# A change to a kernel

A Trainium2 kernel in Tile. Each change is traced through the code before it is run; then its result is given, and at the end why.

## The inputs

From the reference program:

~~~python
D_MODEL = 1024
BATCH = 1
SEQ = 256
DEPTH = 1
D_MIX = D_MODEL
D_LRU = D_MIX // 2
D_ATTN = D_MIX - D_LRU
N_LRU_BLOCKS = 8
LRU_BLOCK = D_LRU // N_LRU_BLOCKS
CONV_WIDTH = 4
LRU_C = 8.0
N_HEADS = 8
HEAD_DIM = D_ATTN // N_HEADS
MOBA_BLOCK = 256
MOBA_TOPK = 3
Q_CHUNK = 32
REL_BUCKETS = 32
REL_MAX_DIST = 128
N_GROUPS = 4
EXPERTS_PER_GROUP = 8
N_EXPERTS = N_GROUPS * EXPERTS_PER_GROUP
EXPERT_TOPK = 2
D_EXPERT = 256
MOE_ROWS = 128
LN_EPS = 1e-5
DEEPNORM_ALPHA = (2.0 * DEPTH) ** 0.25
DEEPNORM_BETA = (8.0 * DEPTH) ** -0.25
N_MOD = 6
D_IN_PROJ = 2 * D_LRU + 3 * D_ATTN
kernel_name = 'hymba_rglru_moba_hmoe_deepnorm_layer'
~~~

The reference program's inputs, by name, type and shape:

~~~text
x: float32 [1, 256, 1024]
c: float32 [1, 1024]
w_ada: float32 [1, 1024, 6144]
b_ada: float32 [1, 6144]
w_in: float32 [1, 1024, 2560]
conv_w: float32 [1, 4, 512]
conv_b: float32 [1, 512]
w_gate_a: float32 [1, 8, 64, 64]
b_gate_a: float32 [1, 8, 64]
w_gate_x: float32 [1, 8, 64, 64]
b_gate_x: float32 [1, 8, 64]
lru_lambda: float32 [1, 512]
rel_bias: float32 [32, 8]
norm_lru_g: float32 [1, 512]
norm_attn_g: float32 [1, 512]
w_out: float32 [1, 1024, 1024]
ln1_g: float32 [1, 1024]
ln1_b: float32 [1, 1024]
w_router_group: float32 [1, 1024, 4]
b_router_group: float32 [1, 4]
w_router_expert: float32 [1, 1024, 32]
b_router_expert: float32 [1, 32]
w1: float32 [1, 32, 1024, 256]
w3: float32 [1, 32, 1024, 256]
w2: float32 [1, 32, 256, 1024]
ln2_g: float32 [1, 1024]
ln2_b: float32 [1, 1024]
~~~

## The kernel

This version passes the check below. Parts that the changes do not touch are left out, as marked.

~~~python
import math
from contextlib import ExitStack
import numpy as np
import concourse.bass as bass
import concourse.tile as tile
from concourse import mybir
from concourse._compat import with_exitstack
F32 = mybir.dt.float32
F32R = mybir.dt.float32r
BF = mybir.dt.bfloat16
I32 = mybir.dt.int32
U32 = mybir.dt.uint32
AF = mybir.ActivationFunctionType
OP = mybir.AluOpType
AX = mybir.AxisListType
PSUM = bass.MemoryType.PSUM
DRAM = bass.MemoryType.DRAM
S, D = 256, 1024
H, DH = 8, 64
NE, DE = 32, 256
KD = D // 128
EPS = 1e-5
ALPHA = 2.0 ** 0.25
LRU_C = 8.0
# ... lines 25 to 27 left out
NS, RS = 4, 9
# ... lines 29 to 37 left out
        self.cols, self.at, self.n = [], {}, 0
# ... lines 39 to 42 left out
        self.at[name] = (self.n, a.shape[1])
# ... lines 44 to 57 left out
def shape_constants(k):
# ... lines 59 to 70 left out
    k.put("flim", np.tile([FO[c] + FW[c] * FN[c] for c in range(3)], (128, 1)))
    at = [(c, FO[c] + FW[c] * j) for c in range(3) for j in range(FN[c])]
# ... lines 73 to 75 left out
    k.put("feid", t)
    k.put("fcls", m.reshape(128, -1))
    k.put("fiota", np.tile(512 * (p // 32 + 1) + p % 32, (128, 1)))
def pack_inputs(i):
    a = Pack()
    a.put("c", i["c"].reshape(128, KD))
    a.put("ident", np.eye(128))
    a.put("bcol", i["b_ada"].reshape(48, 128).T)
    p = np.arange(128)
    a.put("iota", np.tile(p, (128, 1)))
    a.put("slot", p[:, None] + 128 * (np.arange(NU) - UA)[None, :])
# ... lines 87 to 94 left out
    a.put("lcol", np.concatenate([i["ln1_g"].reshape(128, KD), i["ln1_b"].reshape(128, KD)], 1))
# ... lines 96 to 111 left out
    rb = np.concatenate([i["rel_bias"], np.full((1, H), NEG, np.float32)], 0)
    rb = np.ascontiguousarray(np.concatenate([buckets(), rb], 1).astype(np.float32))
    return a, b, wg, rb, np.ascontiguousarray(ln)
PAR = {"cw": 0, "cb": 16, "ba": 20, "bx": 24, "lam": 28, "gl": 32, "ga": 36}
# ... lines 116 to 123 left out
def layer(ctx: ExitStack, tc: tile.TileContext, at_a, at_b, x, w_ada, b_ada, w_in, w_out, w1, w3, w2,
          pack_a, pack_b, w_gate, rb, ln, out, dbg=None):
    nc = tc.nc
    te, ve, se, ge, sy = nc.tensor, nc.vector, nc.scalar, nc.gpsimd, nc.sync
    dbg = dbg or {}
    def dump(name, ap):
        if name in dbg:
            sy.dma_start(dbg[name], ap)
    cst = ctx.enter_context(tc.tile_pool(name="cst", bufs=1))
    drm = ctx.enter_context(tc.tile_pool(name="drm", bufs=1, space=DRAM))
    ctx.enter_context(tc.manual_schedule())
    psc = ctx.enter_context(ExitStack())
    psa = psc.enter_context(tc.tile_pool(name="psa", bufs=1, space=PSUM, reuse_waits="tile"))
    psp = psc.enter_context(tc.tile_pool(name="psp", bufs=3, space=PSUM, reuse_waits="tile"))
    psx_ = ctx.enter_context(ExitStack())
    psx = psx_.enter_context(tc.tile_pool(name="psx", bufs=4, space=PSUM, side="right", reuse_waits="tile"))
    chain = ctx.enter_context(ExitStack())
    tmp = chain.enter_context(tc.tile_pool(name="tmp", bufs=2, side="right", reuse_waits="tile"))
    ch = chain.enter_context(tc.tile_pool(name="ch", bufs=1, side="right", reuse_waits="tile"))
    rowp = ctx.enter_context(tc.tile_pool(name="rowp", bufs=1, reuse_waits="tile"))
    xa = rowp.tile([128, 2048], F32, name="xa")
    xb_ = rowp.tile([128, 2048], F32, name="xb")
    mox = ctx.enter_context(tc.tile_pool(name="mox", bufs=1))
    front = ctx.enter_context(ExitStack())
    misc = front.enter_context(tc.tile_pool(name="mis", bufs=1, reuse_waits="tile")).tile([128, 4096], F32, name="misc")
    early = ctx.enter_context(ExitStack())
    split_pool = early.enter_context(tc.tile_pool(name="spl", bufs=1, reuse_waits="tile"))
    ul = split_pool.tile([128, 2, KD, 256], F32R, name="ul")
    arena = cst.tile([128, 24576], F32, name="arena")
    X = arena[:, 20480:24576]
    def slot(i):
        return arena[:, i * 4096:(i + 1) * 4096]
    def t4(i):
        return X[:, i * 1024:(i + 1) * 1024].rearrange("p (a b) -> p a b", a=4)
    turn = [0]
    def bank(pool=None):
        turn[0] += 1
        return (pool or (psx, psp)[turn[0] % 2]).tile([128, 512], F32, name="b")
    def abank():
        return psa.tile([128, 512], F32, name="a")
    xt = ch.tile([128, 2, D], F32, name="xt")
# ... lines 165 to 168 left out
    def A(name):
        o, w = at_a[name]
        return pka[:, o:o + w]
    def K(name, rows=128):
        o, w = at_b[name]
        return pkb[:rows, o:o + w]
    def P(name, m, n=1):
        o = at_a["par"][0] + PAR[name] + m
        return pka[:, o:o + n]
    ada = w_ada[0].rearrange("(p k) n -> p k n", k=KD)
    win = w_in[0].rearrange("(k p) n -> p k n", p=128)
    wov = w_out[0].rearrange("(k p) n -> p k n", p=128)
    def load(s, src):
        n, w = src.shape[1:]
        t = (slot(s) if isinstance(s, int) else s).rearrange("p (k n) -> p k n", k=n)
        for h in range(2):
            q = slice(h * n // 2, (h + 1) * n // 2)
            sy.dma_start(t[:, q], src[:, q])
        return t
    def load_vec(v, q, s):
        return load(s, ada[:, 4 * q:4 * q + 4, v * D:(v + 1) * D])
    def load_ada(g, q, s):
        return load(s, ada[:, 2 * q:2 * q + 2, g * 2048:(g + 1) * 2048])
    def load_win(j, s):
        return load(s, win[:, :, j * 512:(j + 1) * 512])
    def load_wo(j, s):
        return load(s, wov[:, 4 * j:4 * j + 4])
    se.dma_start(pka, pack_a)
    rbt = misc[:NB + 1, 3072:3464]
    sy.dma_start(xt[:, 0], x[0, 0:128])
    se.dma_start(rbt, rb)
# ... lines 200 to 208 stand in the diff
    negh = cst.tile([128, 2], F32, name="negh")
    ve.memset(negh, -0.5)
    ones32 = ch.tile([128, 32], F32, name="ones32")
    ve.memset(ones32, 1.0)
    avg = ch.tile([128, 1], F32, name="avg")
    ve.memset(avg, 1.0 / (32 * 512))
    inv32 = ch.tile([128, 1], F32, name="inv32")
    ve.memset(inv32, 1.0 / 32)
    onesf = ch.tile([128, 128], F32, name="onesf")
    ge.memset(onesf, 1.0)
    oneb = ch.tile([128, 128], BF, name="oneb")
    ge.memset(oneb, 1.0)
# ... lines 221 to 235 stand in the diff
    ve.tensor_mul(sil, sil, A("c"))
    cd = ch.tile([128, KD, 32], F32, name="cd")
    ve.tensor_copy(cd, sil[:, :, None].to_broadcast([128, KD, 32]))
    sel4 = ident[:, 0:128:32]
    pv = bank(psp)
    te.matmul(pv[:H, :384], rbt[:, 384:392], rbt[:, 0:384], start=True, stop=True)
# ... lines 242 to 287 stand in the diff
            for j in range(4):
                te.matmul(pa[32 * j:32 * j + 32, 0:256], cd[:, k], V1[v, k // 4][:, k % 4, j * 256:(j + 1) * 256],
# ... lines 290 to 302 stand in the diff
    def ahead(n):
        while len(split) < min(n, len(units)):
            w, k, scale = units[len(split)]
            t = split_pool.tile([128, 2, 512], F32R, name="w", bufs=4)
            if scale is None:
                se.activation(t[:, 0], w[:, k], AF.Copy)
                ve.tensor_sub(t[:, 1], w[:, k], t[:, 0])
            else:
                se.activation(t[:, 0], w[:, k], AF.Copy, scale=scale[:, k:k + 1])
                ve.scalar_tensor_tensor(t[:, 1], w[:, k], scale[:, k:k + 1], t[:, 0], op0=OP.mult, op1=OP.subtract)
            split.append(t)
# ... lines 314 to 325 stand in the diff
            if after:
# ... lines 327 to 333 stand in the diff
    p = vec_cols(0)
    ahead(9)
    W["q"] = load_win(2, 3)
    sy.dma_start(wgt, w_gate)
    ge.memset(brows[:, 0], 0.0)
    sy.dma_start(brows[0:128:32, 0], b_ada[4:8])
    AD[1, 0] = load_ada(1, 0, 1)
    ve.tensor_add(mod1[:, 0], p, A("bcol")[:, 0:8])
    shd = misc[:, 3072:3328].rearrange("p (k n) -> p k n", k=KD)
    ve.tensor_copy(shd, mod1[:, 0, :, None].to_broadcast([128, KD, 32]))
    def u_part(k):
        se.activation(ul[:, 0, k], nT[:, k], AF.Identity, scale=mod1[:, 1, k:k + 1], bias=mod1[:, 0, k:k + 1])
        (ge if k % 2 else ve).tensor_scalar(nT[:, k], nT[:, k], mod1[:, 1, k:k + 1], mod1[:, 0, k:k + 1], op0=OP.mult,
                                            op1=OP.add)
        ve.tensor_sub(ul[:, 1, k], nT[:, k], ul[:, 0, k])
    u_part(0)
    u_part(1)
    pb = bank(psx)
    for k in range(KD):
        j = k % 4
        te.matmul(pb[32 * j:32 * j + 32], shd[:, k], W["x"][:, k], start=(k < 4), stop=(k >= 4), skip_group_check=True,
                  tile_position=(0, 32 * j))
    W["k"] = load_win(3, 2)
    sy.dma_start(T, bass.AP(tensor=vrd.tensor, offset=vrd.offset, ap=[[1, 128], [384, H], [1, 256]]))
# ... lines 358 to 361 left out
    def shift(m):
        se.activation(xl[:, m], half(px, m), AF.Identity, bias=xb[:, m:m + 1])
    def conv(m):
        se.activation(xc[:, m], xl[:, m], AF.Identity, scale=P("cw", 12 + m), bias=P("cb", m))
        for j in range(1, 4):
            ve.scalar_tensor_tensor(xc[:, m, j:], xl[:, m, :S - j], P("cw", (3 - j) * 4 + m), xc[:, m, j:],
                                    op0=OP.mult, op1=OP.add)
    def after_y(k):
# ... lines 370 to 373 left out
        elif k == 2:
            pb2 = bank(psp)
# ... lines 376 to 378 left out
        elif k < 7 and k > 2:
# ... lines 380 to 382 left out
    rows_of(W["q"])
    py = proj_T(8, psx, after_y)
    W["v"] = load_win(4, 0)
    gy = nx[:, 1].rearrange("p (m t) -> p m t", m=4)
# ... lines 387 to 389 left out
    ge.tensor_copy(trib, K("before"))
    prior = misc[:, 1792:1857]
    over = misc[:NE, 3456:3520].rearrange("p (a b) -> p a b", a=2)
    def compare_priors():
        row, col = prior[:, :NE], prior[:NE, 2 * NE:]
        ve.tensor_add(row, A("prow")[:, :NE], A("prow")[:, NE:])
        ve.tensor_add(col, A("pcol")[:NE, 0:1], A("pcol")[:NE, 1:2])
        ve.tensor_scalar(over[:, 0], row[:NE], col, None, op0=OP.is_lt)
        ve.scalar_tensor_tensor(over[:, 1], row[:NE], col, K("before")[:NE, :NE], op0=OP.is_equal, op1=OP.mult)
        ve.tensor_add(over[:, 0], over[:, 0], over[:, 1])
    def rank_priors():
        p = bank(psx)
        te.matmul(p[:, :NE], onesf[:NE], over[:, 0], start=True, stop=True)
        ve.tensor_copy(prior[:, NE:2 * NE], p[:, :NE])
    def early_experts():
        row, rank = prior[:, :NE], prior[:, NE:2 * NE]
        ve.tensor_scalar(stat, rank, RS - 0.5, 32.0, op0=OP.is_gt, op1=OP.mult)
        ve.scalar_tensor_tensor(stat, rank, RS + NS - 0.5, stat, op0=OP.is_lt, op1=OP.mult)
        ve.tensor_scalar(e32, rank, 32.0, -32.0 * RS - 128.0 * UA, op0=OP.mult, op1=OP.add)
        ve.tensor_scalar(row, rank, 0.5, 64.0, op0=OP.is_lt, op1=OP.mult)
        ve.tensor_add(cap, stat, row)
        ve.tensor_scalar(row, rank, 1.5, 64.0, op0=OP.is_lt, op1=OP.mult)
        ve.tensor_add(cap, cap, row)
        ve.scalar_tensor_tensor(row, rank, float(NS + 1), row, op0=OP.add, op1=OP.mult)
        ve.tensor_scalar(v512, rank, 2.0, 2.0 * (1 - RS), op0=OP.mult, op1=OP.add)
        ve.tensor_mul(v512, v512, stat)
        ve.tensor_add(v512, v512, row)
        ve.tensor_scalar(v512, v512, 8.0, None, op0=OP.mult)
        ve.tensor_scalar(sel[:, 3], cap, -1.0, None, op0=OP.mult)
        ve.tensor_copy(dat[:, :, 0], K("foff"))
        eid = ch.tile([128, NS + 2], F32, name="eids")
        for j in range(NS + 2):
            ve.scalar_tensor_tensor(row, rank, float(RS + j if j < NS else j - NS), K("e"), op0=OP.is_equal, op1=OP.mult,
                                    accum_out=eid[:, j:j + 1])
        ve.tensor_scalar(eos, eid, 128.0, None, op0=OP.mult)
# ... lines 425 to 430 left out
    eos = ch.tile([128, NS + 2], I32, name="eos")
    dat = ch.tile([128, 3, NE + 1], F32, name="dat")
    def ada_mm(g, q, pt):
        for k in range(2):
            for j in range(4):
                te.matmul(pt[32 * j:32 * j + 32], cd[:, 2 * q + k], AD[g, q][:, k, j * 512:(j + 1) * 512],
                          start=(q == 0 and k == 0), stop=(q == 3 and k == 1), skip_group_check=True, tile_position=(0, 32 * j))
# ... lines 438 to 441 left out
    def vec_mm(v, q, pt):
        o = (v - 4) * 256
        for k in range(4):
            for j in range(4):
                te.matmul(pt[32 * j:32 * j + 32, o:o + 256], cd[:, 4 * q + k], V1[v, q][:, k, j * 256:(j + 1) * 256],
                          start=(q + k == 0), stop=(v == 4 and q == 1 and k == 3), skip_group_check=True,
                          tile_position=(0, 32 * j))
    def vec_rows(v, pt):
        o = (v - 4) * 256
        r = misc[:, 1536:1792] if v == 4 else tmp.tile([128, 256], F32, name="row", bufs=1)
# ... lines 452 to 458 left out
    def after_q(k):
        if k == 0:
            conv(3)
        elif k == 1:
            compare_priors()
        elif k == 3:
            pg = [[], []]
            for m in range(4):
                for g in range(2):
                    if m % 2 == 0:
                        pg[g].append(bank(psx))
                    te.matmul(half(pg[g], m), wg[:, m, g], xc[:, m], start=True, stop=True)
            for m in range(4):
                se.activation(tha[:, m], half(pg[0], m), AF.Tanh, scale=0.5, bias=hb[:, m:m + 1])
                se.activation(thx[:, m], half(pg[1], m), AF.Tanh, scale=0.5, bias=hb[:, 4 + m:5 + m])
        elif k == 5:
            exps(0)
            exps(1)
        elif k == 6:
# ... lines 478 to 480 left out
        elif k == 7:
            rank_priors()
    def exps(m):
        se.activation(av[:, m], tha[:, m], AF.Exp, scale=cs[:, 0, m:m + 1], bias=cs[:, 0, m:m + 1])
    def tanhs(m):
        se.activation(tv[:, m], tha[:, m], AF.Tanh, scale=cs[:, 1, m:m + 1], bias=cs[:, 1, m:m + 1])
    def after_k(k):
# ... lines 488 to 490 left out
        elif k == 1:
            tanhs(1)
            tanhs(2)
        elif k == 2:
            tanhs(3)
            ve.scalar_tensor_tensor(a2, a2, 1.0, tv, op0=OP.add, op1=OP.mult)
        elif k == 3:
            se.activation(a2, a2, AF.Sqrt, scale=0.25)
        elif k == 4:
            ve.tensor_mul(thx, thx, a2)
        elif k == 5:
            for m in range(4):
                ve.tensor_tensor_scan(hs[:, m], av[:, m], thx[:, m], 0.0, op0=OP.mult, op1=OP.add)
        elif k == 7:
            ve.tensor_mul(hs, hs, gy)
    def mod2_out(rows, i):
        t = drm.tile(list(rows.shape), F32, name=f"mod2d{i}")
        sy.dma_start(t, rows)
        return t
    def mod2_in(t, i):
        sy.dma_start(mod2p[:, i], t.rearrange("a n -> (a n)").rearrange("(p k) -> p k", k=KD))
# ... lines 512 to 520 left out
    se.activation(qh[0], pq[0], AF.Copy, scale=DH ** -0.5)
    ve.tensor_scalar(qh[1], pq[1], DH ** -0.5, None, op0=OP.mult)
    ada_mm(1, 1, pa1)
    V1[4, 0] = load_vec(4, 0, 4)
# ... lines 525 to 533 left out
    V1[4, 1] = load_vec(4, 1, 3)
# ... lines 535 to 544 left out
    def scores_mm(i, b, pools=(None, None)):
        n, w = (2, 256) if i else (4, 128)
        for o in range(2):
            SC[i, b + o] = bank(pools[o])
        for c in range(n):
            for o in range(2):
                h = heads(i, b + o)[c]
                m, r = h // 2, (h % 2) * 64
                te.matmul(SC[i, b + o].rearrange("p (a b) -> p a b", a=n)[:, c], qT[r:r + 64, m, i * 128:(i + 1) * 128],
                          kT[r:r + 64, m, 256 - w:256], start=True, stop=True, tile_position=(r, 0))
    def scores(i, b):
# ... lines 556 to 558 left out
        s = tmp.tile([128, 512], F32, name="s")
        z = tmp.tile([128, 12], F32, name="z")
# ... lines 561 to 563 left out
        ve.tensor_reduce(z[:, 0:n], s3, axis=AX.X, op=OP.max, negate=True)
        for c in range(n):
            se.activation(s3[:, c], s3[:, c], AF.Exp, bias=z[:, c:c + 1], accum_out=z[:, 4 + c:5 + c])
    turns = [0]
    def norm(i, b):
        s3, z = AT[i, b]
        n, w = s3.shape[1:]
        ve.reciprocal(z[:, 8:8 + n], z[:, 4:4 + n])
        at = turns[0] % 2 * 512
# ... lines 573 to 576 left out
    def pt(i, b):
        sn, at = AT[i, b]
        n, w = sn.shape[1:]
        p = bank()
# ... lines 581 to 587 left out
    def pv_mm(i, g):
        n = 2 if i else 4
        p = bank()
        for c in range(n):
            for j in range(4 // n):
                for s in range(2):
                    h = heads(i, 2 * g + s)[c]
                    te.matmul(p[s * 64:s * 64 + 64, c * 128:c * 128 + 128], V[:, j, h * 64:(h + 1) * 64],
                              AT[i, 2 * g + s][:, (j * n + c) * 128:(j * n + c) * 128 + 128], start=(j == 0),
                              stop=(j == 4 // n - 1), skip_group_check=True, tile_position=(0, 64 * s))
        m0, o = 2 * g, i * 128
        q = p[:, 0:n * 128].rearrange("p (m t) -> p m t", m=n)
        se.activation(sqa[:, m0:m0 + n, o:o + 128], q, AF.Square)
        for m in range(n):
            se.activation(mT[:, 4 + m0 + m, o:o + 128], q[:, m], AF.Copy, scale=P("ga", m0 + m))
    V = xb_[:, 0:1024].rearrange("p (i d) -> p i d", i=2)
    sqa = t4(3)
    pvv = [bank(psp) for _ in range(2)]
    def v_part(k):
        ahead(32 + k + 4)
        t = split[32 + k]
        for i in range(2):
            for wa, ua in parts3:
                te.matmul(pvv[i], ul[:, ua, k, i * 128:(i + 1) * 128], t[:, wa], start=(k + wa + ua == 0),
                          stop=(k == KD - 1 and wa == 1))
    def rms_rows(sq, pool=None):
        w = sq.shape[2]
        p = bank(pool)
        for m in range(4):
            te.matmul(p[32 * m:32 * m + 32, :w], ones32, sq[:, m], start=True, stop=True, skip_group_check=True,
                      tile_position=(0, 32 * m))
        row = tmp.tile([128, 256], F32, name="row", bufs=1)[:, :w]
        se.activation(row, p[:, :w], AF.Copy)
        return row
    def rms_cols(row, r, pool=None):
        n = r.shape[1]
        p2 = bank(pool)
        for i in range(n):
            te.matmul(p2[:, i:i + 1], row[:, i * 128:(i + 1) * 128], avg, start=True, stop=True)
        rstd_of(r, p2[:, :n])
    def wo_mm(i, h, part, pool=None):
        p = bank(pool)
# ... lines 630 to 634 left out
    def base(i, h):
        p = wo_mm(i, h, 0)
        sl = slice(h * 512, (h + 1) * 512)
        t = tmp.tile([128, 512], F32, name="s")
        ve.scalar_tensor_tensor(t, p, rl[:, i:i + 1], g1b[:, sl], op0=OP.mult, op1=OP.mult)
        ve.scalar_tensor_tensor(xt[:, i, sl], xt[:, i, sl], ALPHA, t, op0=OP.mult, op1=OP.add)
    g1b = xb_[:, 1024:2048]
    for h in range(2):
        ge.partition_broadcast(g1b[:, h * 512:(h + 1) * 512], rows1[32 * h:32 * h + 1])
    rl = ch.tile([128, 2], F32, name="rl")
    ra = ch.tile([128, 2], F32, name="ra")
# ... lines 646 to 648 left out
    scores_mm(0, 0, (psx, psx))
# ... lines 650 to 652 left out
    row = rms_rows(sqt, psx)
    ahead(40)
# ... lines 655 to 657 left out
    V1[5, 0] = load_vec(5, 0, 0)
    rms_cols(row, rl, psx)
    for k in range(5, KD):
# ... lines 661 to 664 left out
    late = ctx.enter_context(tc.tile_pool(name="lat", bufs=1, reuse_waits="tile"))
    last = late.tile([128, 4096], F32, name="last")
    V1[5, 1] = load_vec(5, 1, last)
    merge = ctx.enter_context(ExitStack())
    merge_pool = merge.enter_context(tc.tile_pool(name="mrg", bufs=1, reuse_waits="tile"))
    mT = merge_pool.tile([128, 8, 256], F32, name="mT")
    lnb = merge_pool.tile([128, 2, D], F32, name="lnb")
    for m in range(4):
        ve.tensor_scalar(mT[:, m], hs[:, m], P("gl", m), None, op0=OP.mult)
    sy.dma_start(lnb.rearrange("p i d -> p (i d)"), bass.AP(tensor=ln.tensor, offset=ln.offset, ap=[[0, 128], [1, 2 * D]]))
    pa2 = abank()
    ex = {"w1": w1[0].rearrange("e (p k) f -> (e p) (k f)", k=KD), "w3": w3[0].rearrange("e (p k) f -> (e p) (k f)", k=KD),
          "w2": w2[0].rearrange("e (p k) f -> (e p) (k f)", k=2)}
    srows = []
    def load_static(e, part):
# ... lines 680 to 682 left out
        src = ex[("w1", "w3", "w2")[part]][bass.ds(srows[e], 128)]
        sy.dma_start(place[e][1] if part == 2 else place[e][0][:, part * 2048:(part + 1) * 2048], src)
    w2_at = [arena[:, o:o + 2048] for o in (8192, 10240, 4096, 6144, 20480, 22528)]
    place = [(slot(4), w2_at[0]), (slot(3), w2_at[1]), (slot(0), w2_at[2]), (last, w2_at[3]), (misc, w2_at[4])]
# ... lines 687 to 689 left out
    wr = K("wr").rearrange("p (k e) -> p k e", k=KD)
    wsh = t4(1).rearrange("p a b -> p (a b)")[:, 0:KD * 108].rearrange("p (k e) -> p k e", k=KD)
    x2, n2 = xt, nx
# ... lines 693 to 696 left out
    ve.tensor_scalar(aid, ident, ALPHA, None, op0=OP.mult)
    def bn(i, src):
        st = tmp.tile([128, 2, 6], F32, name="bst")
        mv = tmp.tile([128, 2], F32, name="bmv", bufs=4)
        for h in range(2):
            ve.bn_stats(st[:, h], src[:, h * 512:(h + 1) * 512])
        return st, mv
    def bn_end(st, mv):
        rs = tmp.tile([128, 1], F32, name="brs", bufs=4)
        ve.bn_aggr(mv, st)
        rstd_of(rs, mv[:, 1:2])
        return mv, rs
    def z_start():
        return tmp.tile([128, 2, 6], F32, name="bst"), tmp.tile([128, 2], F32, name="bmv", bufs=4)
    def z_half(i, h, b, st, mv):
        sl = slice(h * 512, (h + 1) * 512)
        t = tmp.tile([128, 512], F32, name="s")
        ve.scalar_tensor_tensor(t, b, ra[:, i:i + 1], g1b[:, sl], op0=OP.mult, op1=OP.mult)
        ve.tensor_add(xt[:, i, sl], xt[:, i, sl], t)
        ve.bn_stats(st[:, h], xt[:, i, sl])
    def x2_of(i, mv, rs):
        for h in range(2):
            sl = slice(h * 512, (h + 1) * 512)
            ve.scalar_tensor_tensor(n2[:, i, sl], xt[:, i, sl], mv[:, 0:1], lnb[:, 0, sl], op0=OP.subtract, op1=OP.mult)
# ... lines 721 to 730 stand in the diff
        return zT
    def raw_mm(i, zT):
        p = bank(psp)
        for k in range(KD):
            te.matmul(p[:, 0:36], zT[:, k], wsh[:, k, 0:36], start=(k == 0), stop=(k == KD - 1))
        return p
    def raw_end(i, p, st):
        mv, rs = st
        t = tmp.tile([128, 36], F32, name="lgr")
        ve.scalar_tensor_tensor(t, crow[:, 0:36], mv[:, 0:1], p[:, :36], op0=OP.mult, op1=OP.add)
        ve.scalar_tensor_tensor(t, t, rs, crow[:, 72:108], op0=OP.mult, op1=OP.add)
        return t
    def logits(i, t, st):
        mv, rs = st
        ve.scalar_tensor_tensor(t, crow[:, 36:72], mv[:, 0:1], t, op0=OP.mult, op1=OP.add)
        ve.scalar_tensor_tensor(lg[:, i, 0:36], t, rs, crow[:, 108:144], op0=OP.mult, op1=OP.add)
    def cols_of(v):
        return v[:, :, None].to_broadcast([128, KD, 36])
    wsd = ch.tile([128, KD, 36], F32, name="wsd")
    wsum = ch.tile([128, 144], F32, name="wsum")
    def constants():
        ve.tensor_tensor(wsh[:, :, 36:72], wr, cols_of(mod2p[:, 1]), op=OP.mult)
        ve.tensor_tensor(wsh[:, :, 0:36], wsh[:, :, 36:72], cols_of(A("lcol")[:, 0:8]), op=OP.mult)
        ve.tensor_tensor(wsh[:, :, 72:108], wsh[:, :, 36:72], cols_of(A("lcol")[:, 8:16]), op=OP.mult)
        ve.tensor_reduce(wsum[:, 0:108], wsh.rearrange("p k e -> p e k"), axis=AX.X, op=OP.add)
    def constants_mm():
        p = bank(psp)
        te.matmul(p[:, 0:108], onesf, wsum[:, 0:108], start=True, stop=True)
        se.activation(crow[:, 0:72], p[:, 0:72], AF.Copy, scale=-1.0)
        se.activation(crow[:, 72:108], p[:, 72:108], AF.Copy)
    def constants_shift():
        ve.tensor_tensor(wsd, wr, cols_of(mod2p[:, 0]), op=OP.mult)
        ve.tensor_reduce(wsum[:, 108:144], wsd.rearrange("p k e -> p e k"), axis=AX.X, op=OP.add)
    def constants_shift_mm():
        p = bank(psp)
        te.matmul(p[:, 0:36], onesf, wsum[:, 108:144], start=True, stop=False)
        te.matmul(p[:, 0:36], onesf[0:1], K("br", 1), start=False, stop=True)
# ... lines 768 to 774 left out
    def top(i):
        ve.max(sm[:, i], lg[:, i, NE:40])
        ve.max_index(gi[:, i], sm[:, i], lg[:, i, NE:40])
        ve.tensor_scalar(mk[:, i], K("grp"), gi[:, i, 0:1], NEG, op0=OP.not_equal, op1=OP.mult)
# ... lines 779 to 781 left out
        for k in range(2):
            ve.tensor_scalar(om[:, k, i], K("e"), ei[:, i, k:k + 1], None, op0=OP.is_equal)
# ... lines 784 to 796 left out
    row = rms_rows(sqa[:, :, 0:128])
# ... lines 798 to 802 left out
    rms_cols(row, ra[:, 0:1])
# ... lines 804 to 806 left out
    scores_mm(1, 2, (psp, psp))
    scores(1, 2)
    bs = [wo_mm(0, h, 1, psx) for h in range(2)]
# ... lines 810 to 819 left out
    pv_mm(1, 0)
    vec_mm(5, 1, pa2)
    for j in range(4):
        te.matmul(pa2[32 * j:32 * j + 32, 256:512], ident[:, 32 * j:32 * j + 1].to_broadcast([128, 32]), brows[:, 1, 256:512],
                  start=False, stop=True, skip_group_check=True, tile_position=(0, 32 * j))
    row3 = cd.rearrange("p k n -> p (k n)")
    se.activation(row3, pa2[:, 256:512], AF.Copy)
    statics((3, 0), (3, 1))
    pt(1, 2)
    norm(1, 3)
    base(1, 0)
    zT0 = raw_T(0)
    x2_of(0, *lnst[0])
    pt(1, 3)
    st0 = bn_end(*bn(0, x2[:, 0]))
    constants_shift_mm()
# ... lines 836 to 849 stand in the diff
        se.activation(n2[:, i].rearrange("p (k q) -> p k q", k=KD), x2[:, i].rearrange("p (q k) -> p k q", k=KD),
                      AF.Identity, scale=rs, bias=nmr[:, i:i + 1])
    norms(0, *st0)
    sl4 = mox.tile([128, 3, 2, 2], F32, name="sl4")
    s2 = ch.tile([128, 2, NE], F32, name="s2")
    omv = ch.tile([128, 2, 2, NE], F32, name="omv")
    ohs = wsd.rearrange("p k e -> p (k e)")[:, 0:256].rearrange("p (i t) -> p i t", i=2)
    def early_slots(i, ranks):
        ve.tensor_add(s2[:, i], ranks, v512)
        ve.tensor_mul(omv[:, :, i], om[:, :, i], s2[:, i:i + 1].to_broadcast([128, 2, NE]))
        ve.tensor_reduce(sl4[:, 0, :, i], omv[:, :, i], axis=AX.X, op=OP.add)
        ve.tensor_scalar(ohs[:, i], K("fiota"), sl4[:, 0, 0, i:i + 1], None, op0=OP.is_equal)
        ve.scalar_tensor_tensor(ohs[:, i], K("fiota"), sl4[:, 0, 1, i:i + 1], ohs[:, i], op0=OP.is_equal, op1=OP.add)
    def early_rows(i):
        for k in range(KD):
            te.matmul(pgs[k // 4][:, k % 4 * 128:k % 4 * 128 + 128], n2[:, i, k * 128:(k + 1) * 128], ohs[:, i],
                      start=(i + k % 4 == 0), stop=(i == 1), skip_group_check=True)
    te.matmul(pl0[:, 64:96], trib, mb[:, 0], start=True, stop=True)
    bs.append(wo_mm(1, 1, 1, psx))
    zs = z_start()
    z_half(1, 0, bs[0], *zs)
    early_slots(0, pl0[:, 64:96])
    pgs = [bank(psp) for _ in range(2)]
    early_rows(0)
    statics((2, 2), (3, 2))
    z_half(1, 1, bs[1], *zs)
    lnst.append(bn_end(*zs))
    nhl = []
    def high_part(i):
        nhl.append(rowp.tile([128, 2, D], F32R, name=("xa", "xb")[i]))
        se.activation(nhl[i][:, 0], n2[:, i], AF.Copy)
# ... lines 881 to 892 stand in the diff
    for j in range(4):
        te.matmul(acc[1][j // 2][:, j % 2 * 256:j % 2 * 256 + 256], ident[:, 32 * j:32 * j + 1].to_broadcast([128, 128]), row3,
                  start=True, stop=True)
    acc_init(0, 1)
    for h in range(2):
        se.activation(g2b[:, h * 512:(h + 1) * 512], acc[1][h], AF.Copy)
    x2_of(1, *lnst[1])
    st1 = bn(1, x2[:, 1])
    st1 = bn_end(*st1)
    t1 = raw_end(1, pl1, lnst[1])
    norms(1, *st1)
    merge.close()
    fifth = ctx.enter_context(tc.tile_pool(name="fif", bufs=1, reuse_waits="tile")).tile([128, 4096], F32, name="fifth")
    place.append((fifth, w2_at[5]))
    statics((4, 2), (5, 0), (5, 1), (5, 2))
# ... lines 908 to 914 left out
    p = bank(psp)
# ... lines 916 to 924 left out
    gw = mox.tile([128, 2, 2], F32, name="gw")
    gt = ch.tile([128, 2, 8], F32, name="gt")
    ns = ch.tile([128, NE], F32, name="ns")
    gr = ch.tile([128, 4 * NE + 3], F32, name="gr")
    inc = ch.tile([128, 3, NE + 1], F32, name="inc")
    g4 = gr[:, 0:4 * NE].rearrange("p (c e) -> p c e", c=4)
    def c3(name):
        return K(name).rearrange("p (c e) -> p c e", c=3)
    cls = ch.tile([128, 3, NE], F32, name="cls")
    jnk = ch.tile([128, 3, NE], F32, name="jnk")
    eid = ch.tile([128, 2], F32, name="eid")
    eof = mox.tile([128, 2], I32, name="eof")
    eng_sp = mybir.EngineType.SP
    at_of = {}
    def bring(c, ks, to):
        for k in ks:
            if (c, k) not in at_of:
                r = sum(FN[:c]) + k
                at_of[c, k] = nc.values_load(eof[r:r + 1, 0:1], engines=[eng_sp], min_val=0, max_val=(NE - 1) * 128)
        return [(at_of[c, k], q) for k, q in zip(ks, to)]
    def bring_all(l, halves=False):
        for part, name in enumerate(("w1", "w3")):
            for row, q in l:
                sy.dma_start(place[q][0][:, part * 2048:(part + 1) * 2048], ex[name][bass.ds(row, 128)])
        for cols in (slice(0, 512), slice(512, 1024)) if halves else (slice(0, 1024),):
            for row, q in l:
                sy.dma_start(place[q][1].rearrange("p (j n) -> p j n", j=2)[:, :, cols],
                             ex["w2"][bass.ds(row, 128)].rearrange("p (j n) -> p j n", j=2)[:, :, cols])
    early_slots(1, rk[:, 1])
    ve.tensor_sub(ns, n_all, cap)
    ve.tensor_tensor(g4, ns[:, None, :].to_broadcast([128, 4, NE]), K("fthr").rearrange("p (c e) -> p c e", c=4), op=OP.is_gt)
    ve.tensor_sub(cls, g4[:, 0:3], g4[:, 1:4])
# ... lines 957 to 968 stand in the diff
    se.activation(gs[:, 2], gs[:, 2], AF.Exp)
    warm = ch.tile([128, 1], F32, name="warm")
    se.activation(warm, ones32[:, 0:1], AF.Silu)
    kept_d = drm.tile([128, 9 * NE], F32, name="keptd")
    se.dma_start(kept_d, keepers.rearrange("p c e -> p (c e)"))
    early_rows(1)
    xs0 = x2[:, 0].rearrange("p (k t) -> p k t", k=KD)
    for k in range(KD):
        q, sc, sh = pgs[k // 4][:, k % 4 * 128:k % 4 * 128 + 128], mod2p[:, 1, k:k + 1], mod2p[:, 0, k:k + 1]
        if k > 3:
# ... lines 979 to 984 stand in the diff
                for o, w, q in groups:
                    te.matmul(ph[o:o + w, a * 256:(a + 1) * 256], xs[:, k, o:o + w],
                              place[q][0].rearrange("p (a k f) -> p a k f", a=2, k=KD)[:, a, k], start=(k == 0),
                              stop=(k == KD - 1), skip_group_check=True, tile_position=(0, o))
    first = [(32 * g, 32, g) for g in range(4)]
    ph0 = abank()
    products(ph0, first, xs0)
    ge4 = ch.tile([128, 2, NE], F32, name="ge4")
    ve.tensor_mul(sel[:, 0:3], cls, inc[:, :, 0:NE])
    ve.tensor_reduce(ns, sel.rearrange("p c e -> p e c"), axis=AX.X, op=OP.add)
    ve.tensor_tensor(ge4, rkc[:, 0:2], cap[:, None, :].to_broadcast([128, 2, NE]), op=OP.is_ge)
    ve.tensor_tensor(s2, rkc[:, 0:2], ns[:, None, :].to_broadcast([128, 2, NE]), op=OP.add)
    ve.tensor_mul(s2, s2, ge4)
    ve.tensor_mul(omv, om, s2[:, None].to_broadcast([128, 2, 2, NE]))
    ve.tensor_reduce(sl4[:, 1], omv, axis=AX.X, op=OP.add)
    slf = mox.tile([128, NF, 4], F32, name="slf")
    ve.tensor_tensor(sl4[:, 2], sl4[:, 0], sl4[:, 1], op=OP.max)
    ve.tensor_sub(slf, sl4[:, 2].rearrange("p a b -> p (a b)")[:, None, :].to_broadcast([128, NF, 4]),
                  A("fbase")[:, :, None].to_broadcast([128, NF, 4]))
    ve.scalar_tensor_tensor(gs[:, 3], gs[:, 2], 1.0, gs[:, 1], op0=OP.add, op1=OP.mult)
    ve.reciprocal(gw[:, 0], gs[:, 3])
# ... lines 1006 to 1009 left out
    mo = ctx.enter_context(tc.tile_pool(name="mo", bufs=1, side="right", reuse_waits="tile"))
    xg = [mo.tile([128, KD, 256], F32, name="xg0")]
    psc.close()
    pms = [ctx.enter_context(tc.tile_pool(name=f"pm{b}", bufs=1, space=PSUM, reuse_waits="tile")) for b in range(4)]
# ... lines 1014 to 1016 left out
    xg.append(mo.tile([128, KD, 256], F32, name="xg1"))
    oh = mox.tile([128, 2, 256], F32R, name="oh")
# ... lines 1019 to 1034 left out
    def gather(sls, x):
        n = 128 * len(sls)
        for i in range(2):
            for c, sl in enumerate(sls):
                for h, part in enumerate(sl if isinstance(sl, tuple) else (sl,)):
                    cols = slice(64 * h, 64 * h + 64) if isinstance(sl, tuple) else slice(0, 128)
                    o, row = oh[:, i, c * 128:(c + 1) * 128][:, cols], A("iota")[:, cols]
                    ve.tensor_scalar(o, row, part[:, i:i + 1], None, op0=OP.is_equal)
                    ve.scalar_tensor_tensor(o, row, part[:, 2 + i:3 + i], o, op0=OP.is_equal, op1=OP.add)
        def run():
            for b in range(4):
# ... lines 1046 to 1051 left out
                for k in (2 * b, 2 * b + 1):
                    q = p[:, (k % 2) * 256:(k % 2) * 256 + n]
                    sc, sh = mod2p[:, 1, k:k + 1], mod2p[:, 0, k:k + 1]
                    if b % 2:
                        se.activation(xg[x][:, k, :n], q, AF.Identity, scale=sc, bias=sh)
# ... lines 1057 to 1062 left out
    yh = mo.tile([128, D], F32R, name="yh")
    yl = mo.tile([128, D], F32R, name="yl")
    hh = mo.tile([128, 256], F32, name="hh")
    hT = mo.tile([128, 2, 128], F32, name="hT")
    def combine(h):
        sl = slice(h * 512, (h + 1) * 512)
        for y in (yh, yl):
            for i in range(2):
                te.matmul(acc[i][h], G[:, i * 128:(i + 1) * 128], y[:, sl], start=False, stop=False, skip_group_check=True)
    def unit(groups, col, x=0, c=0, then=None, ph=None, end=False):
        before = ph is None
        ws = mo.tile([128, 1], F32, name="ws", bufs=2)
        def weights():
            junk = mo.tile([128, 512], F32, name="ys", bufs=2)
            ve.scalar_tensor_tensor(junk, srow, col, wrow, op0=OP.is_equal, op1=OP.mult, accum_out=ws)
# ... lines 1078 to 1102 left out
        ps = [mbank() for _ in range(2)]
        for j, h in ((0, 0), (0, 1), (1, 0), (1, 1)) if len(groups) == 4 and not end else ((0, 0), (1, 0), (0, 1), (1, 1)):
            for o, w, q in groups:
                te.matmul(ps[h][o:o + w], hT[:, j, o:o + w], place[q][1][:, j * 1024 + h * 512:j * 1024 + (h + 1) * 512],
                          start=(j == 0), stop=(j == 1), skip_group_check=True, tile_position=(0, o))
        low = []
        for h, p in enumerate(ps):
            ys = mo.tile([128, 512], F32, name="ys", bufs=2)
# ... lines 1111 to 1115 left out
            for o in range(0, 512, q):
                sl = slice(h * 512 + o, h * 512 + o + q)
# ... lines 1118 to 1122 left out
    tmp = mo
    lnb2 = xg[1].rearrange("p k t -> p (k t)").rearrange("p (i d) -> p i d", i=2)
    lnr = mo.tile([128, 512], F32, name="lnr")
    ge.memset(lnr, 0.0)
    for i in range(2):
        ge.dma_start(lnr[64 * i:64 * i + 33:32], ln[2 + i:3 + i].rearrange("a (h n) -> (a h) n", h=2))
    def ln2_rows():
        for j in range(4):
            ge.partition_broadcast(lnb2[:, j // 2, j % 2 * 512:j % 2 * 512 + 512], lnr[32 * j:32 * j + 1])
    st = mo.tile([128, 2, 2, 6], F32, name="st")
    def last_rows():
        for h in range(2):
            if rows_end:
                y = rows_end.pop(0)
                for i in range(2):
                    te.matmul(acc[i][h], Gs[:, i * 128:(i + 1) * 128], y, start=False, stop=False, skip_group_check=True)
            else:
                combine(h)
            for i in range(2):
                ve.bn_stats(st[:, i, h], acc[i][h])
    def finish():
        ot = arena[:, 2 * D:4 * D].rearrange("p (i d) -> p i d", i=2)
        cols = [slice(h * 512, (h + 1) * 512) for h in range(2)]
        pe = [mbank() for _ in range(2)]
        for h in range(2):
            te.matmul(pe[h], ident[:, 64 + 32 * h:65 + 32 * h].to_broadcast([128, 128]), lnr, start=True, stop=False)
        mv = mo.tile([128, 2, 2], F32, name="mvs")
        rs = mo.tile([128, 2], F32, name="rss")
        for i in range(2):
            ve.bn_aggr(mv[:, i], st[:, i])
        rstd_of(rs, mv[:, :, 1])
        dg = hh[:, 0:128]
        se.activation(dg, ident, AF.Copy, scale=rs[:, 1:2])
        def center(i, h):
            ve.scalar_tensor_tensor(ot[:, i, cols[h]], acc[i][h], mv[:, i, 0:1], lnb2[:, 0, cols[h]], op0=OP.subtract, op1=OP.mult)
        def scale(i, h):
            ve.scalar_tensor_tensor(ot[:, i, cols[h]], ot[:, i, cols[h]], rs[:, i:i + 1], lnb2[:, 1, cols[h]], op0=OP.mult, op1=OP.add)
        def store(i, h):
            sy.dma_start(out[0, i * 128:(i + 1) * 128, cols[h]], ot[:, i, cols[h]])
# ... lines 1162 to 1200 left out
    def long():
# ... lines 1202 to 1210 left out
        def K(name):
            o, w = at_b[name]
            return pkb[:, o:o + w]
# ... lines 1214 to 1221 left out
        blk, inc = [take(3 * NE).rearrange("p (a e) -> p a e", a=3) for _ in range(2)]
# ... lines 1223 to 1225 left out
        jnk = take(NE)
# ... lines 1227 to 1240 left out
        ve.tensor_scalar(r, ns, 192.0, None, op0=OP.is_gt)
# ... lines 1242 to 1253 left out
        ve.scalar_tensor_tensor(r[:, 0:8], K("e")[:, 0:8], 4.0, n32_.to_broadcast([128, 8]), op0=OP.mult, op1=OP.is_lt,
                                accum_out=un[:, 0:1])
# ... lines 1256 to 1271 left out
        ve.scalar_tensor_tensor(base_b, q1, 2.0, q2, op0=OP.mult, op1=OP.add)
        ve.tensor_tensor(cm, rk[:, None].to_broadcast([128, 2, 2, NE]), both(ts), op=OP.is_lt)
        ve.scalar_tensor_tensor(base_b, base_b, 32.0, thr, op0=OP.mult, op1=OP.subtract)
# ... lines 1275 to 1281 left out
        ve.tensor_reduce(sl4, omv, axis=AX.X, op=OP.add)
# ... lines 1283 to 1285 left out
        def unit(u, ng, at, x, c, then=None):
# ... lines 1287 to 1293 left out
        def fetch(a, ks, at, what="132", sync=False, have=False):
            n = sync_n if sync else pool_n
            def one(k, to, name):
                if sync:
                    row = nc.values_load(eoi[a][0:1, k:k + 1], engines=[mybir.EngineType.SP], min_val=0, max_val=(NE - 1) * 128)
# ... lines 1299 to 1346 left out
        def first_of_c(at, what="132", sync=True):
# ... lines 1348 to 1425 left out
~~~

## The check

Each version is built for the chip and then run in the instruction-level simulator with its race detector on. The run must end, and the outputs must be finite and agree with the reference within bounds. A version can fail by a data race, a semaphore race, a deadlock, NaN or inf, wrong values, a read of memory that it has not written, or a refusal by the build. The simulator fills memory that was never written with NaN and refuses most reads of bytes that still belong to an earlier tile. Tile gives a tile its slot at its first write; tiles of one tag take their slots in the order in which the code first writes them, while other ready work may be reordered; a deadlock over slots is found when the kernel is built.

## Change 1, to the kernel above

~~~diff
--- before.py
+++ after.py
@@ -200,9 +200,10 @@
     sy.dma_start(xt[:, 1], x[0, 128:256])
     AD, W = {}, {}
     V1 = {}
-    V1[1, 0] = load_vec(1, 0, 0)
-    V1[1, 1] = load_vec(1, 1, 1)
-    W["x"] = load_win(0, 2)
+    W["x"] = slot(2).rearrange("p (k n) -> p k n", k=KD)
+    for a in range(2):
+        V1[1, a] = load(a, ada[:, :, D + a * 512:D + a * 512 + 512])
+        sy.dma_start(W["x"][:, 4 * a:4 * a + 4], win[:, 4 * a:4 * a + 4, 0:512])
     V1[0, 0] = load_vec(0, 0, 3)
     V1[0, 1] = load_vec(0, 1, 4)
     ident = A("ident")
@@ -221,15 +222,6 @@
     def rstd_of(dst, var):
         ve.tensor_scalar(dst, var, EPS, None, op0=OP.add)
         ge.tensor_tensor(dst, dst, negh[:, :dst.shape[1]], op=OP.pow)
-    def stats(src):
-        st = tmp.tile([128, 2, 6], F32, name="bst")
-        mv = tmp.tile([128, 2], F32, name="bmv", bufs=4)
-        rs = tmp.tile([128, 1], F32, name="brs", bufs=4)
-        for h in range(2):
-            ve.bn_stats(st[:, h], src[h] if isinstance(src, (list, tuple)) else src[:, h * 512:(h + 1) * 512])
-        ve.bn_aggr(mv, st)
-        rstd_of(rs, mv[:, 1:2])
-        return mv, rs
     sil = ch.tile([128, KD], F32, name="sil")
     se.activation(sil, A("c"), AF.Tanh, scale=0.5)
     ve.tensor_scalar(sil, sil, 0.5, 0.5, op0=OP.mult, op1=OP.add)
@@ -242,46 +234,77 @@
     vr = misc[:H, 2048:2432]
     nx = ch.tile([128, 2, D], F32, name="nx")
     nxT = [bank(psx) for _ in range(4)]
-    for i in range(2):
-        mv, rs = stats(xt[:, i])
-        ve.tensor_scalar(nx[:, i], xt[:, i], mv[:, 0:1], rs, op0=OP.subtract, op1=OP.mult)
+    lnx = [(tmp.tile([128, 2, 6], F32, name="bst"), tmp.tile([128, 2], F32, name="bmv", bufs=4),
+            tmp.tile([128, 1], F32, name="brs", bufs=4)) for _ in range(2)]
+    def x_stats(i, h):
+        ve.bn_stats(lnx[i][0][:, h], xt[:, i, h * 512:(h + 1) * 512])
+    def x_scale(i):
+        ve.bn_aggr(lnx[i][1], lnx[i][0])
+        rstd_of(lnx[i][2], lnx[i][1][:, 1:2])
+    def x_norm(i):
+        ve.tensor_scalar(nx[:, i], xt[:, i], lnx[i][1][:, 0:1], lnx[i][2], op0=OP.subtract, op1=OP.mult)
         for k in range(KD):
             te.transpose(nxT[k // 2][:, (k % 2) * 256 + i * 128:(k % 2) * 256 + i * 128 + 128],
                          nx[:, i, k * 128:(k + 1) * 128], ident)
+    x_stats(0, 0)
+    x_stats(0, 1)
+    x_scale(0)
+    x_stats(1, 0)
+    x_norm(0)
+    x_stats(1, 1)
+    x_scale(1)
+    x_norm(1)
     nT = X[:, 2048:4096].rearrange("p (k t) -> p k t", k=KD)
-    for b in range(4):
+    def n_parts(b):
         q = slice(2 * b, 2 * b + 2)
         n = nxT[b].rearrange("p (k t) -> p k t", k=2)
         se.activation(ul[:, 0, q], n, AF.Copy)
-        ve.tensor_copy(nT[:, q], n)
         ve.tensor_sub(ul[:, 1, q], n, ul[:, 0, q])
-    ve.tensor_copy(vr, pv[:H, :384])
+    def n_copy(b):
+        ve.tensor_copy(nT[:, 2 * b:2 * b + 2], nxT[b].rearrange("p (k t) -> p k t", k=2))
     vrd = drm.tile([H, 384], F32, name="vrd")
-    se.dma_start(vrd, vr)
     T = xa.rearrange("p (h j) -> p h j", h=H)
     hb = ch.tile([128, 8], F32, name="hb")
-    ge.tensor_scalar(hb, P("ba", 0, 8), 0.5, None, op0=OP.mult)
     sp = ch.tile([128, 6, 4], F32, name="sp")
-    lam = P("lam", 0, 4)
-    a_, w_, s_, q_, acc_, r_ = [sp[:, i] for i in range(6)]
-    ve.tensor_scalar(a_, lam, -1.0, None, op0=OP.mult)
-    ve.tensor_tensor(a_, a_, lam, op=OP.max)
-    se.activation(w_, a_, AF.Exp, scale=-1.0)
-    ge.tensor_scalar(s_, w_, 2.0, None, op0=OP.add)
-    ve.reciprocal(s_, s_)
-    ge.tensor_mul(s_, s_, w_)
-    ge.tensor_mul(q_, s_, s_)
-    ge.memset(acc_, 1.0 / 19)
-    for n in range(8, -1, -1):
-        ge.tensor_mul(acc_, acc_, q_)
-        ge.tensor_scalar(acc_, acc_, 1.0 / (2 * n + 1), None, op0=OP.add)
-    ge.tensor_mul(acc_, acc_, s_)
-    ve.tensor_scalar(r_, lam, -1.0, 0.0, op0=OP.mult, op1=OP.max)
-    ge.tensor_scalar(acc_, acc_, 2.0, None, op0=OP.mult)
-    ge.tensor_add(r_, r_, acc_)
     cs = ch.tile([128, 2, 4], F32, name="cs")
-    ge.tensor_scalar(cs[:, 0], r_, -0.5 * LRU_C, None, op0=OP.mult)
-    ge.tensor_scalar(cs[:, 1], r_, 0.5 * LRU_C, None, op0=OP.mult)
+    def bias_rows():
+        ve.tensor_copy(vr, pv[:H, :384])
+        se.dma_start(vrd, vr)
+    def gate_constants():
+        ge.tensor_scalar(hb, P("ba", 0, 8), 0.5, None, op0=OP.mult)
+        lam = P("lam", 0, 4)
+        a_, w_, s_, q_, acc_, r_ = [sp[:, i] for i in range(6)]
+        ve.tensor_scalar(a_, lam, -1.0, None, op0=OP.mult)
+        ve.tensor_tensor(a_, a_, lam, op=OP.max)
+        se.activation(w_, a_, AF.Exp, scale=-1.0)
+        ge.tensor_scalar(s_, w_, 2.0, None, op0=OP.add)
+        ve.reciprocal(s_, s_)
+        ge.tensor_mul(s_, s_, w_)
+        ge.tensor_mul(q_, s_, s_)
+        ge.memset(acc_, 1.0 / 19)
+        for n in range(8, -1, -1):
+            ge.tensor_mul(acc_, acc_, q_)
+            ge.tensor_scalar(acc_, acc_, 1.0 / (2 * n + 1), None, op0=OP.add)
+        ge.tensor_mul(acc_, acc_, s_)
+        ve.tensor_scalar(r_, lam, -1.0, 0.0, op0=OP.mult, op1=OP.max)
+        ge.tensor_scalar(acc_, acc_, 2.0, None, op0=OP.mult)
+        ge.tensor_add(r_, r_, acc_)
+        ge.tensor_scalar(cs[:, 0], r_, -0.5 * LRU_C, None, op0=OP.mult)
+        ge.tensor_scalar(cs[:, 1], r_, 0.5 * LRU_C, None, op0=OP.mult)
+    def scale_mm(a):
+        pa = abank()
+        for k in range(KD):
+            for j in range(4):
+                te.matmul(pa[32 * j:32 * j + 32, 0:128], cd[:, k], V1[1, a][:, k, j * 128:(j + 1) * 128], start=(k == 0),
+                          stop=(k == KD - 1), skip_group_check=True, tile_position=(0, 32 * j))
+        r = tmp.tile([128, 256], F32, name="row", bufs=1)[:, 0:128]
+        ve.tensor_copy(r, pa[:, 0:128])
+        return r
+    def scale_end(a, r):
+        p = bank(psp)
+        te.matmul(p[:, 0:4], r, sel4, start=True, stop=True)
+        q = slice(4 * a, 4 * a + 4)
+        ve.scalar_tensor_tensor(mod1[:, 1, q], p[:, 0:4], 1.0, A("bcol")[:, 8 + 4 * a:12 + 4 * a], op0=OP.add, op1=OP.add)
     def vec_cols(v):
         pa = abank()
         for k in range(KD):
@@ -290,13 +313,17 @@
                           start=(k == 0), stop=(k == KD - 1), skip_group_check=True, tile_position=(0, 32 * j))
         r = tmp.tile([128, 256], F32, name="row", bufs=1)
         ve.tensor_copy(r, pa[:, 0:256])
-        p = bank(psp if v else psx)
+        p = bank(psx)
         for s in range(2):
             te.matmul(p[:, s:8:2], r[:, s * 128:(s + 1) * 128], sel4, start=True, stop=True)
         return p[:, 0:8]
     mod1 = ch.tile([128, 2, 8], F32, name="mod1")
-    p = vec_cols(1)
-    ve.scalar_tensor_tensor(mod1[:, 1], p, 1.0, A("bcol")[:, 8:16], op0=OP.add, op1=OP.add)
+    n_parts(0)
+    r = scale_mm(0)
+    n_parts(1)
+    scale_end(0, r)
+    n_parts(2)
+    n_parts(3)
     units, split = [], []
     def rows_of(w, scale=None):
         units.extend((w, k, scale) for k in range(KD))
@@ -314,12 +341,14 @@
     def half(bs, m):
         return bs[m // 2][:, (m % 2) * 256:(m % 2) * 256 + 256]
     parts3 = ((0, 0), (0, 1), (1, 0))
-    def proj_T(u, pool, after=None):
+    def proj_T(u, pool, after=None, mid=None, most=None):
         bs = [bank(pool) for _ in range(2)]
         for k in range(KD):
-            ahead(u + k + 4)
+            ahead(most(k) if most else u + k + 4)
             t = split[u + k]
             for m in range(4):
+                if mid and m == 2:
+                    mid(k)
                 for a, b in parts3:
                     te.matmul(half(bs, m), t[:, a, m * 128:(m + 1) * 128], ul[:, b, k], start=(k + m % 2 + a + b == 0),
                               stop=(k == KD - 1 and a == 1), skip_group_check=True)
@@ -327,7 +356,20 @@
                 after(k)
         return bs
     rows_of(W["x"], mod1[:, 1])
-    px = proj_T(0, psp)
+    row = [None]
+    def after_x(k):
+        if k < 4:
+            n_copy(k)
+        if k == 1:
+            bias_rows()
+        if k == 2:
+            row[0] = scale_mm(1)
+        elif k == 6:
+            gate_constants()
+    def mid_x(k):
+        if k == 3:
+            scale_end(1, row[0])
+    px = proj_T(0, psp, after_x, mid_x, lambda k: 4 if k < 4 else 8)
     W["y"] = load_win(1, 0)
     sy.dma_start(pkb, pack_b)
     rows_of(W["y"])
@@ -721,10 +763,10 @@
         for h in range(2):
             sl = slice(h * 512, (h + 1) * 512)
             ve.scalar_tensor_tensor(xt[:, i, sl], n2[:, i, sl], rs, lnb[:, 1, sl], op0=OP.mult, op1=OP.add)
-    def raw_T(i):
+    def raw_T(i, pool=None):
         zT = t4(3 * i).rearrange("p a b -> p (a b)").rearrange("p (k t) -> p k t", k=KD)
         for b in range(2):
-            p = bank(psp)
+            p = bank(pool or psp)
             for k in range(4):
                 te.transpose(p[:, k * 128:(k + 1) * 128], xt[:, i, 4 * b + k::KD], ident)
             se.activation(zT[:, 4 * b:4 * b + 4], p.rearrange("p (a t) -> p a t", a=4), AF.Copy)
@@ -836,14 +878,14 @@
     pv_mm(1, 1)
     pl0 = raw_mm(0, zT0)
     constants_mm()
+    row = rms_rows(sqa[:, :, 128:256], psp)
     t0 = raw_end(0, pl0, lnst[0])
     logits(0, t0, st0)
     top(0)
     base(1, 1)
     statics((4, 0), (4, 1), (0, 2), (1, 2))
-    row = rms_rows(sqa[:, :, 128:256], psp)
+    rms_cols(row, ra[:, 1:2], psp)
     bs = [wo_mm(1, 0, 1, psx)]
-    rms_cols(row, ra[:, 1:2], psp)
     nmr = ch.tile([128, 2], F32, name="nmr")
     def norms(i, mv, rs):
         ge.tensor_scalar(nmr[:, i:i + 1], mv[:, 0:1], rs, -1.0, op0=OP.mult, op1=OP.mult)
@@ -881,12 +923,12 @@
     def low_part(i, eng):
         eng.tensor_sub(nhl[i][:, 1], n2[:, i], nhl[i][:, 0])
     high_part(0)
+    zT1 = raw_T(1, psx)
     psx_.close()
     accp = ctx.enter_context(tc.tile_pool(name="accp", bufs=1, space=PSUM, side="right", reuse_waits="tile"))
     acc = [[accp.tile([128, 512], F32, name=f"acc{i}{h}") for h in range(2)] for i in range(2)]
     def acc_init(i, h):
         te.matmul(acc[i][h], aid, x2[:, i, h * 512:(h + 1) * 512], start=True, stop=False, skip_group_check=True)
-    zT1 = raw_T(1)
     acc_init(0, 0)
     pl1 = raw_mm(1, zT1)
     g2b = mox.tile([128, D], F32, name="g2b")
@@ -957,12 +999,6 @@
     ve.tensor_mul(dat[:, :, 1:], cls, c3("fmul"))
     ve.tensor_tensor_scan(inc.rearrange("p c e -> p (c e)"), K("fseg"), dat.rearrange("p c e -> p (c e)"), 0.0,
                           op0=OP.mult, op1=OP.add)
-    ve.scalar_tensor_tensor(jnk, inc[:, :, 1:], K("feid"), c3("fcls"), op0=OP.is_le, op1=OP.mult, accum_out=eid[:, 0:1])
-    ve.tensor_scalar(eof[:, 0:1], eid[:, 0:1], NE - 1.0, 128.0, op0=OP.min, op1=OP.mult)
-    flag = mox.tile([128, 1], I32, name="flag")
-    ve.tensor_tensor(gr[:, 4 * NE:], inc[:, :, NE], K("flim"), op=OP.is_gt)
-    ve.tensor_reduce(eid[:, 1:2], gr[:, 3 * NE:], axis=AX.X, op=OP.add)
-    ve.tensor_copy(flag, eid[:, 1:2])
     se.activation(rkc, p[:, 0:96].rearrange("p (i e) -> p i e", i=3), AF.Copy)
     for i in range(2):
         se.activation(gt[:, i], lg[:, i, NE:40], AF.Exp, bias=gs[:, 0, i:i + 1], accum_out=gs[:, 1, i:i + 1])
@@ -979,6 +1015,12 @@
             se.activation(xs0[:, k], q, AF.Identity, scale=sc, bias=sh)
         else:
             ve.tensor_scalar(xs0[:, k], q, sc, sh, op0=OP.mult, op1=OP.add)
+    ve.scalar_tensor_tensor(jnk, inc[:, :, 1:], K("feid"), c3("fcls"), op0=OP.is_le, op1=OP.mult, accum_out=eid[:, 0:1])
+    ve.tensor_scalar(eof[:, 0:1], eid[:, 0:1], NE - 1.0, 128.0, op0=OP.min, op1=OP.mult)
+    flag = mox.tile([128, 1], I32, name="flag")
+    ve.tensor_tensor(gr[:, 4 * NE:], inc[:, :, NE], K("flim"), op=OP.is_gt)
+    ve.tensor_reduce(eid[:, 1:2], gr[:, 3 * NE:], axis=AX.X, op=OP.add)
+    ve.tensor_copy(flag, eid[:, 1:2])
     def products(ph, groups, xs):
         for a in range(2):
             for k in range(KD):
~~~

### Trace

1. The hunks, in order.
- H1: `V1[1, a]` becomes all k by a 512-column half, in slots 0 and 1. `W["x"]` (slot 2) loads in two k-halves.
- H2: `stats` removed.
- H3: layer norm split into `x_stats`, `x_scale`, `x_norm` (tags bst, bmv, brs). `n_parts` and `n_copy` read `nxT` (psx). `bias_rows` reads `pv` (psp). New `gate_constants`, `scale_mm` (psa, tag row), `scale_end` (psp).
- H4: `vec_cols` always uses psx. `n_parts(0..3)`, `scale_mm(0)`, `scale_end(0)` run early.
- H5: `proj_T` gains `mid` and `most`.
- H6: `after_x` and `mid_x` hook into the first projection.
- H7: `raw_T` takes a pool.
- H8: `rms_rows` and `rms_cols` for i=1 move earlier.
- H9: `raw_T(1, psx)` moves before `psx_.close()`.
- H10, H11: the `eof` and `flag` block moves after the `xs0` loop.

2. H1 shapes. The source is [128, 8, 512], so `load` takes n=8 and views a 4096-column slot as 8 × 512. `W["x"][:, 4a:4a+4]` and `win[:, 4a:4a+4, 0:512]` are both [128, 4, 512], and a=0,1 cover k 0..7. The shapes agree.

3. Does `mod1[:, 1]` keep its values? `scale_mm(a)` sums over k, with `cd[:, k]` stationary and moving columns D + 512a + 128j..+128, into partitions 32j..32j+31. Every partition of quadrant j holds scale[512a + 128j + t] at column t. The first trip k=0 has start on each j. The Trainium skill, page "PSUM — Partial Sum Buffer", states that a start clears the bits only on the quadrants written, so the four groups are independent. `scale_end` computes r.T @ sel4, where sel4 picks partitions 0, 32, 64, 96. So p[t, j] = scale[(4a+j)·128 + t], and the column is k = 4a+j. `bcol` column 8+4a+j is b_ada row 8+4a+j, offset 1024 + 128(4a+j). In the old code, column 2j+s held 256j + 128s + t = 128(2j+s) + t, the same layout. One PSUM input per VectorE instruction is legal. Values match.

4. H3 tags. `bst` has 2 slots and two tiles, first written in the order 0, 1. `bmv` and `brs` have 4 slots. `x_norm(0)` reads `lnx[0][2]` after `x_scale(0)`, and `x_scale(1)` follows both `x_stats(1, h)`. `x_stats(1, 0)` sits between the GpSimd pow and `x_norm(0)` without touching their bytes. No printed line still calls `stats`; the printed later users call `bn` and `bn_end`. Calls in left-out lines cannot be seen.

5. Is `mod1[:, 1, 4:8]` read before `scale_end(1)` writes it? With `most` = 4 for k<4, trip k=0 builds units 0..3, which read `scale[:, 0:4]`, written by `scale_end(0)`. Trips 1..3 add nothing. `mid_x(3)` writes columns 4..7. Trip k=4 calls `ahead(8)` and builds units 4..7. `row[0]` is set in `after_x(2)`, before `mid_x(3)`. The write precedes the first read.

6. Tag w has 4 slots. Units 4..7 need the slots of units 0..3, whose last matmuls were issued in trips 0..3. All four are issued before `ahead(8)`. Trip 7 asks `ahead(8)` and reads `split[7]`, which exists. No cycle arises.

7. The psp count, 3 slots, is the tightest new point. First writes in order:
- `pv`: slot one, read only by `bias_rows` in `after_x(1)`.
- `scale_end(0)` p: slot two, read at once by VectorE.
- `bs[0]` at k=0, m=0: slot three.
- `bs[1]` at k=0, m=2: needs a release. The `scale_end(0)` tile is released after its one read, issued before `proj_T`. That read does not depend on any projection matmul.
- `scale_end(1)` p at k=3, m=2: `bs[0]` and `bs[1]` are held until `shift`, so it needs the slot of `pv`. `ve.tensor_copy(vr, pv[:H, :384])` was issued in `after_x(1)` and depends only on the early matmul.

Could `bs[1]` be bound to the slot of `pv` instead? The copy out of `pv` sits on VectorE behind `n_copy(0)` and `n_copy(1)`, which need only the transposes, and behind the splits of units 0..3, which need `scale_end(0)`. None of these waits on a projection matmul, so even that binding resolves. The harder case would be `scale_end(1)` waiting on a `bs` slot, but slots come from the free pool, and at that point only two tiles remain live. The count peaks at three.

8. The matmul of `scale_end(1)` lands inside the open groups of `bs`. Its start clears bits in its own tile's bank, and two live tiles hold different banks. `scale_mm(1)` writes psa, also a separate bank. The partial sums are untouched.

9. psa (1 slot) and tag row (1 slot). The psa order is `scale_mm(0)`, `scale_mm(1)`, `vec_cols(0)`, and each is released by its own `ve.tensor_copy`. The row of `scale_mm(0)` is last read by the `scale_end(0)` matmul, before `scale_mm(1)` writes. The row of `scale_mm(1)` is read at k=3, before `vec_cols(0)`. Only columns 0:128 are written and only those are read.

10. psx: the four `nxT` tiles now live until `n_copy(0..3)` in `after_x(0..3)`. No psx bank is taken in that window. The next is in `vec_cols(0)`, after all four copies. `n_parts` has ScalarE and VectorE reading one bank, ordered through `ul[:, 0, q]`. `n_copy` follows the subtract on VectorE, which already waited on ScalarE. `nT` is first read in `u_part`, later.

11. Slot reuse. `load_win(1, 0)` overwrites slot 0 after `scale_mm(0)`. `load_ada(1, 0, 1)` overwrites slot 1 after `scale_mm(1)`. Both are write-after-read on `arena`, with the reads issued first. `vrd` is written at k=1 and read by the `T` load later. `hb` and `cs`, written at k=6, are first read in `after_q`. `vr` at misc 2048:2432 does not meet `shd` at 3072:3328.

12. H8. `rms_rows` reads `sqa[:, :, 128:256]`, written by `pv_mm(1, 0)` for m 0,1 and `pv_mm(1, 1)` for m 2,3, both earlier. In psp, `pl0` stays live up to the `pl0[:, 64:96]` uses. The `constants_mm` and `rms_rows` banks are freed by ScalarE copies, and the `rms_cols` bank follows them. The peak is three. `base(1, 1)` takes a bank from left-out lines of `wo_mm`; it is freed by its own VectorE read. `ra[:, 1:2]` is written before `z_half(1, 0)`.

13. H9. `raw_T(1, psx)` reads `xt[:, 1]` after both `z_half(1, h)` and before `x2_of(1)`. It takes two psx banks while `bs[0]` and `bs[1]` have had their readers issued, so at most four are live. `accp` reuses these banks after the close, with `reuse_waits="tile"` on both pools. The `acc` writes must wait on the ScalarE copies into `zT`, the same mechanism that covers the VectorE reads of `bs`. `zT` is `t4(3)`, the bytes of `sqa`, whose last read is the `rms_rows` moved earlier.

14. H10, H11. The block reads `inc`, `gr`, and constants, all written before its new place. Could `keepers` cover `gr[:, 4*NE:]`, `jnk` or `eid`, now unwritten at the `kept_d` DMA? Its definition is left out. It is 9·NE wide in the form p c e. `gr` is a separate tile of 131 columns, and `jnk` and `eid` are separate tiles, so none can be part of one such view as printed. `bring` and the readers of `flag` are not called between the old and new place; the `xs0` loop and `early_rows(1)` do not use them. `mox` is still open for `flag`.

15. Weighing. No step reached a fault. The riskiest new access is the psp bank of `scale_end(1)`, taken while both projection banks are held. It is closed by `if k == 1: bias_rows()`, which frees `pv` two trips earlier. Next is the read of `mod1[:, 1, 4:8]`, closed by `lambda k: 4 if k < 4 else 8`. A slot deadlock at build remains the possible failure. The forecast is a pass.

Verdict before the run: it passes the check (chance of passing: 80 in 100).

### Result

The version passed the check. It also gave the right result on a Trainium2 chip.

## Why change 1 passed

A near version deadlocked:

~~~text
DeadlockException: Deadlock detected!
Tile b_315 (needed by I-316, InstMatmult from kernel.py::305) is waiting for a slot of tag 'b' (without tag= or offset=, a tile's tag is its name) of pool 'psp' (bufs=3); all of that tag's slots are held by b_129, b_221, b_222.
If the tiles on a line above must be live at the same time, raise bufs= for their tag or give some of them another tag.
  line 1464, in kernel: with tile.TileContext(nc) as tc:
~~~

From that version to this one:

~~~diff
--- before.py
+++ after.py
@@ -361,8 +361,8 @@
         if k < 4:
             n_copy(k)
+        if k == 1:
+            bias_rows()
         if k == 2:
             row[0] = scale_mm(1)
-        elif k == 5:
-            bias_rows()
         elif k == 6:
             gate_constants()
~~~

The tightest place is pool `psp` (bufs=3, tag 'b') during the first projection. `proj_T(0, psp, ...)` holds two banks, `bs[0]` and `bs[1]`, until readers issued after the loop. `mid_x(3)` calls `scale_end(1, ...)`, which takes a further `bank(psp)`. The third slot belongs to `pv`, whose printed reader is `ve.tensor_copy(vr, pv[:H, :384])` in `bias_rows`.

The rule comes from the message and the code: a tile gets no slot while three tiles of its tag are live, and under `tc.manual_schedule()` a reader that queues on its engine behind work that needs the new tile frees nothing in time. `if k == 1: bias_rows()` issues that copy two trips before the request.

In the near version the call stood under `elif k == 5`. The message does not name the variables, but line 305 is `te.matmul(p[:, 0:4], r, sel4, start=True, stop=True)` in `scale_end`, and b_315 is numbered after all three holders, so it is the `p` of `scale_end(1)`. The `psp` tiles taken before it are `pv`, the `p` of `scale_end(0)`, whose one read is issued before `proj_T`, and the two `bs` tiles, which leaves `pv` for b_129 and `bs` for b_221 and b_222. On VectorE the copy out of `pv` then sits behind the `scalar_tensor_tensor` of `scale_end(1)` and the splits of `ahead(8)`, which need the blocked matmul. The `bs` groups cannot finish either, because units 4..7 read `mod1[:, 1, 4:8]`.

Tile found that deadlock while building, so no program reached a chip. In the earlier passing kernel the copy out of `pv` was issued before any projection.

The trace in hindsight. Step 7 decided it: it counted `pv`, the `scale_end(0)` tile, `bs[0]`, `bs[1]` and the `scale_end(1)` tile against three slots and named `if k == 1: bias_rows()` as the release, the line the near version lacks. Step 12 is wrong in one detail: the bank of `base(1, 1)` comes from the printed line `p = bank(pool)` in `wo_mm`, and with no pool given the parity of `turn[0]` picks `psx` or `psp`. The trace also missed that two `scale_end` calls replace the one bank of `vec_cols(1)`, which shifts that parity for later `bank()` calls without a pool; the pass shows that this did no harm.

Some steps rested on left-out lines: step 4 on unseen calls to `stats`, step 7 on the readers of `px`, steps 12 and 13 on `wo_mm` and other live banks, step 14 on `keepers`, where excluding `gr`, `jnk` and `eid` rested on their being printed as separate tiles. Steps 7 and 13 also assumed how Tile assigns and reuses slots. The pass settles these for this build, including the remaining doubt of a slot deadlock.

To carry over. When a hook inside an open accumulation loop takes another tile from a PSUM pool, count the tiles of that tag that are live at that trip, and confirm that the last reader of the tile it must replace is issued earlier and does not queue behind work that needs the new tile.
